# A change to a kernel

A Trainium2 kernel in raw Bass. Each change is traced through the code before it is run; then its result is given, and at the end why.

## The inputs

From the reference program:

~~~python
D_MODEL = 1024
BATCH = 1
SEQ = 256
DEPTH = 1
GRID_W = 64
D_MIX = D_MODEL
EPS = 1e-6
CONV_W = 256
CONV_K = 3
NA_HEADS = 4
NA_DH = 64
NA_W = NA_HEADS * NA_DH
NA_KH = 8
NA_KW = 16
GDN_HEADS = 4
GDN_DK = 128
GDN_DV = 128
GDN_W = GDN_HEADS * GDN_DV
GDN_CONV_K = 3
GDN_CHUNK = 64
GDN_QKV = 2 * GDN_HEADS * GDN_DK + GDN_W
IN_SPLITS = (CONV_W, CONV_W, CONV_W, NA_W, NA_W, NA_W, GDN_QKV, GDN_W, 2 * GDN_HEADS, 2 * GDN_HEADS)
D_IN = 3 * CONV_W + 3 * NA_W + GDN_QKV + GDN_W + 4 * GDN_HEADS
N_GROUPS = 4
EXPERTS_PER_GROUP = 8
N_EXPERTS = N_GROUPS * EXPERTS_PER_GROUP
TOP_K = 2
D_EXPERT = 512
MOE_BLOCK = 256
GLA_HEADS = 4
GLA_DK = 64
GLA_DV = 128
GLA_RANK = 16
GLA_TAU = 16.0
GLA_CHUNK = 64
MOBA_HEADS = 8
MOBA_HD = 64
MOBA_BLOCK = 256
MOBA_TOPK = 3
MOBA_QCHUNK = 64
ROPE_THETA = 10000.0
MIX_WIDTH = GLA_HEADS * GLA_DV + MOBA_HEADS * MOBA_HD
IN_WIDTH = sum(IN_SPLITS_2)
PEER_HEADS = 8
PEER_NKEYS = 128
PEER_N = PEER_NKEYS * PEER_NKEYS
PEER_QDIM = 256
def setup_inputs(seed=0):
    out = dict(first_inputs(seed))
    for name, value in second_inputs(seed + 1).items():
        if name != "x":
            out[name + "_2"] = value
    return out
def setup_inputs(seed=0):
    import zlib
    import numpy as np
    out = dict(_drawn_inputs(seed))
    spreads = {}
    factors = {'norm_mix_w': 4.188,
     'norm_ffn_w': 3.7,
     'na_rpb': 7.917,
     'gdn_a_log': 2.82,
     'gdn_norm_w': 8.0,
     'router_group_b': 8.0,
     'router_expert_b': 28.648,
     'norm1_w_2': 3.247,
     'gla_b_alpha_2': 3.115,
     'gla_out_norm_w_2': 6.069,
     'moba_q_norm_w_2': 8.0,
     'moba_k_norm_w_2': 8.0,
     'mix_scale_2': 16.398,
     'norm2_w_2': 64.0,
     'peer_w_query_2': 3.62,
     'peer_subkeys_2': 3.635,
     'peer_u_2': 4.283,
     'peer_v_2': 3.717}
    for name, (base, spread) in spreads.items():
        noise = np.random.default_rng([zlib.crc32(name.encode()), seed]).standard_normal(out[name].shape)
        drawn = base * np.exp(spread * noise) if base else spread * noise
        out[name] = __import__('jax').numpy.asarray(drawn.astype(out[name].dtype))
    for name, factor in factors.items():
        out[name] = (out[name] * factor).astype(out[name].dtype)
    return out
~~~

## The kernel

This version passes the check below. Parts that the changes do not touch are left out, as marked.

~~~python
from contextlib import ExitStack
import numpy as np
import concourse.bass as bass
from concourse import mybir
F32 = mybir.dt.float32
U32 = mybir.dt.uint32
ALU = mybir.AluOpType
ACT = mybir.ActivationFunctionType
AX = mybir.AxisListType
P = 128
T = 256
TT = T // P
D = 1024
# ... lines 14 to 19 left out
ROW_W, N_ROWS = 64, T // 64
# ... lines 21 to 25 left out
N_EXP, N_GRP, EPG = 32, 4, 8
# ... lines 27 to 33 left out
RING = 6
# ... lines 35 to 78 left out
def window_bias(rpb):
    tok = np.arange(T)
    row, col = tok // ROW_W, tok % ROW_W
# ... lines 82 to 89 left out
def head_jobs():
    jobs = [("xT0", 4, "D"), ("xT1", 5, "D"), ("xT2", 6, "A"), ("xT3", 7, "A"), ("ada0", 0, "D"), ("ada2", 1, "D"),
# ... lines 92 to 140 left out
    add("ad7", "A")
    add("bc6", "D")
    add("uB0", "A")
    add("uB1", "A")
# ... lines 145 to 147 left out
    jobs += [("yT0", 4, "A"), ("yT1", 5, "A")]
    return jobs
# ... lines 150 to 159 left out
HEAD_TILES = ([("ada", n, f"ada{n}", n) for n in (0, 2)] + [("in", 4, "k1", 4)]
# ... lines 161 to 168 left out
class Jobs:
    def __init__(self, jobs, ops=(), banks=8):
        self.banks = banks
        self.names = [name for name, _ in jobs]
        self.engine = dict(jobs)
        self.at = {name: i for i, (name, _) in enumerate(jobs)}
        self.ops = dict(ops)
        assert len(self.at) == len(jobs)
    def bank(self, name):
        return self.at[name] % self.banks
# ... lines 179 to 183 left out
    def before(self, name):
        return self.names[self.at[name] - self.banks] if self.at[name] >= self.banks else None
def expert_jobs():
    jobs = [("g00", "D"), ("g01", "D")]
    for p in range(PAIRS):
        jobs += [(f"a{p}", "A"), (f"b{p}", "D")]
        if p < PAIRS - 1:
            jobs += [(f"g{p + 1}0", "D"), (f"g{p + 1}1", "D")]
        jobs.append((f"at{p}", "D"))
        if p:
            jobs += [(f"sc{p - 1}{n}", "D") for n in range(4)]
        jobs.append((f"pt{p}", "D"))
        jobs += [(f"y{p}0", "D"), (f"y{p}1", "D")]
    return jobs + [(f"sc{PAIRS - 1}{n}", "D") for n in range(4)]
LATE_QUERIES = ((0, 2), (1, 0), (1, 1), (1, 2), (0, 3), (1, 3))
STEPS = 5
def block2_jobs():
    def some(eng, *names):
        return [(name, eng) for name in names]
    jobs = some("A", "nT00") + some("D", "nT01") + some("A", "pq0", "pk0") + some("D", "sr0", "gr0", "gqk0")
    jobs += some("A", "nT10") + some("D", "nT11") + some("A", "pv0", "al0", "gvv0") + some("D", "qT0", "kT0")
    jobs += some("A", "ggt0") + some("D", "s00", "s01", "s02", "s03") + some("A", "pq1", "pk1") + some("D", "sr1")
# ... lines 206 to 215 stand in the diff
MID = Jobs([("w00", "D"), ("w01", "D"), ("w10", "D"), ("w11", "D"), ("h00", "A"), ("h01", "D"), ("h10", "A"),
            ("h11", "D"), ("lg", "D"), ("rk", "D")], ops=[("rk", 2)])
BLK2 = Jobs(block2_jobs(), ops=[(f"{n}{t}", 2) for n in ("pq", "pk", "al") for t in range(TT)]
            + [(f"go{t}{p}", 3) for t in range(TT) for p in range(2)] + [(f"s1{g}", 2) for g in range(4)]
            + [(f"{n}T{t}0", 4) for n in "nx" for t in range(TT)], banks=6)
# ... lines 221 to 241 stand in the diff
            + [(i, 1) for i in range(n - 8, n)])
PICKS = batches(16 * TT * PH)
UV_PLAN = uv_plan(16 * TT * PH)
UV_TURN = [sum(UV_PLAN[m][0] == UV_PLAN[i][0] for m in range(i + 1)) for i in range(len(UV_PLAN))]
B2_LAST = ("pq1", "pk1", "gqk1", "pv1", "gvv1", "ggt1")
PAIRS = N_EXP // 2
# ... lines 248 to 255 left out
    def wait(self, more=0):
# ... lines 257 to 259 left out
def two_blocks(nc, io):
    ctx = ExitStack()
    with ctx:
        def sb(name, shape, dt=F32):
            return ctx.enter_context(nc.sbuf_tensor(name, shape, dt))
        def sem(name):
            return ctx.enter_context(nc.semaphore(name))
        ring = sb("ring", [P, RING, 4096])
        x = sb("x", [P, TT, D])
        hT = sb("hT", [P, KC, T])
        mod = sb("mod", [P, 4, D])
# ... lines 271 to 275 left out
        work = sb("work", [P, WORK])
# ... lines 277 to 279 left out
        def W(at, *shape):
            n = 1
            for s in shape:
                n *= s
            assert at + n <= WORK
            v = work[:, at:at + n]
            if len(shape) == 2:
                v = v.rearrange("p (a b) -> p a b", a=shape[0])
            if len(shape) == 3:
                v = v.rearrange("p (a b c) -> p a b c", a=shape[0], b=shape[1])
            return v
# ... lines 291 to 306 left out
        part = W(7712, 2, 512)
# ... lines 308 to 334 left out
        act_d = W(8960, 4, T)
# ... lines 336 to 348 left out
        elm = R(TT, N_EXP)
# ... lines 350 to 375 left out
        kst = W(14336, TT, LH, LDK)
        st = [None] + [W(14848 + 256 * c, LH // 2, LDV) for c in range(3)]
        sc = [W(4096, AH, P), W(4096, AH, T)]
        pT = [W(1024, AH, P), W(2048, AH, 2, P)]
# ... lines 380 to 386 stand in the diff
        N_ROUTE, N_STEP = TT * NG, TT * PH
        cand = W(10240, 2, 16, 16)
        oh = W(10752, 2, 16, 16)
        sv = W(11264, 4, 16)
# ... lines 391 to 399 left out
        gates = W(11680, N_ROUTE, 2, 16)
# ... lines 401 to 446 left out
        ps = [ctx.enter_context(nc.psum_tensor(f"ps{i}", [P, 512], F32)) for i in range(8)]
        landed = [sem(f"landed{i}") for i in range(RING)]
        w_used = sem("w_used")
# ... lines 450 to 465 left out
        head_landed = [sem(f"head_landed{i}") for i in range(RING)]
# ... lines 467 to 514 left out
        s_done = sem("s_done")
        s_free = sem("s_free")
# ... lines 517 to 531 left out
        b2 = sem("b2")
        b2_d = sem("b2_d")
        b2_a = sem("b2_a")
# ... lines 535 to 538 left out
        tok_ready = sem("tok_ready")
# ... lines 540 to 551 left out
        uv_landed = [sem(f"uv_landed{i}") for i in range(UV_PLACES)]
# ... lines 553 to 561 left out
        N_HEAD = len(HEAD_TILES) + 2
        N_MOE = 3 * N_EXP
        tiles2 = [io["w_in_2"][n, :, :] for n in range(6)]
        tiles2 += [io["w_out_2"][n, :, :] for n in range(2)]
        tiles2 += [io["peer_w_query"][n, :, :] for n in range(4)]
# ... lines 567 to 573 stand in the diff
                return uv_own[place - 12]
            return ring[:, (3 + place // 2) % RING, place % 2 * 2 * D:place % 2 * 2 * D + 2 * D]
        def u_row(i):
            return uv_rows(i)[:, 0:D]
# ... lines 578 to 580 left out
        def _(sp):
# ... lines 582 to 586 left out
            def head_tile(i):
                kind, n, _, sl = HEAD_TILES[i]
                before = [k for k in range(i) if HEAD_TILES[k][3] == sl]
                if before:
                    sp.wait_ge(hd, HEAD_AT[HEAD_TILES[before[-1]][2]] + 1)
# ... lines 592 to 613 left out
            sp.dma_start(mod[:, :, :].rearrange("p a d -> p (a d)"), io["b_ada"][:, 2 * D:6 * D].to_broadcast([P, 4 * D]))\
# ... lines 615 to 617 left out
            for n in range(2):
                sp.wait_ge(hd, HEAD_AT[("ad5", "ad6")[n]] + 1)
                sp.dma_start(ring[:, (N_HEAD - 2 + n) % RING, :], io["w_out"][n, :, :]).then_inc(head_landed[1 + n], 16)
            def expert_tile(e, l, sl):
                v = io[("expert_w1", "expert_w3", "expert_w2")[l // 2]]
                sp.dma_start(ring[:, sl, :], v[e, :, :]).then_inc(landed[sl], 16)
            sp.wait_ge(hd, HEAD_AT["ad7"] + 1)
            expert_tile(1, 3, (N_HEAD + 3) % RING)
            sp.wait_ge(hd, HEAD_AT["oB1"] + 1)
            sp.wait_ge(gdn_done, 1)
            for l in range(3):
                expert_tile(l % 2, l, (N_HEAD + l) % RING)
            for l in range(4, 6):
                sp.wait_ge(w_used, l - 3)
                expert_tile(l % 2, l, (N_HEAD + l) % RING)
            with sp.Fori(1, N_EXP // 2) as i:
                for l in range(6):
                    sp.wait_ge(w_used, i * 6 + (l - 3))
                    expert_tile(i * 2 + l % 2, l, (N_HEAD + l) % RING)
            for i in range(len(tiles2)):
                n2 = N_HEAD + N_MOE + i
                if i < RING:
                    sp.wait_ge(w_used, N_MOE + i - 3)
                else:
                    sp.wait_ge(b2, BLK2.done(B2_LAST[i - RING]))
                sp.dma_start(ring[:, n2 % RING, :], tiles2[i]).then_inc(landed[n2 % RING], 16)
# ... lines 644 to 650 left out
        def _(act):
# ... lines 652 to 672 left out
            for g in (2, 3):
                act.activation(hT[:, 2 * g:2 * g + 2, :], halves(done(f"xT{g}")), ACT.Copy).then_inc(ev_a, 1)
# ... lines 675 to 708 left out
            act.sem_inc(gab_act, 1)
# ... lines 710 to 730 left out
            act.sem_inc(gab_act, 1)
# ... lines 732 to 756 left out
            def ada_row(i):
                act.activation(part[:, i % 2, :], done(f"ad{i}")[:, :], ACT.Copy).then_inc(ev_a, 1)
# ... lines 759 to 796 left out
            for t in range(TT):
                root(t)
                act.wait_ge(mid, MID.done(f"h{t}0"))
                act.activation(hT[:, 0:4, t * P:(t + 1) * P], heads_of(ps[MID.bank(f"h{t}0")]), ACT.Copy).then_inc(mid_a, 1)
# ... lines 801 to 805 left out
            many = act.value_load(flag[0:1, 0:1], min_val=0, max_val=1)
            with act.If(many == 0):
                for p in range(PAIRS):
# ... lines 809 to 811 left out
                    act.activation(sil, ps[FAST.bank(f"a{p}")][:, :], ACT.Silu).then_inc(f_a, 1)
            with act.Else():
                with act.Fori(0, N_EXP // 2) as i:
                    for u in range(2):
                        for c in range(2):
                            act.wait_ge(s_done, i * 16 + (8 * u + c + 1))
                            act.activation(sil_d[:, 2 * c:2 * c + 2, :],
                                           ps[c][:, :].rearrange("p (a b) -> p a b", a=2), ACT.Silu).then_inc(s_act, 1)
            def bdone(name):
                act.wait_ge(b2, BLK2.done(name))
# ... lines 822 to 845 left out
            def gla_log(t):
# ... lines 847 to 851 left out
                act.wait_ge(b2_a, BLK2.taken(f"al{t}"))
# ... lines 853 to 873 left out
            def gla_out(t):
# ... lines 875 to 881 left out
                act.wait_ge(b2_a, BLK2.taken(f"go{t}1"))
                act.activation(o_rs[:, 4 * t:4 * t + 4], o_ms[:, 4 * t:4 * t + 4], ACT.Sqrt, scale=1.0 / LDV,
                               bias=eps).then_inc(o_rt, 1)
            def query(t, g):
                move(qp[t][g], f"q{t}{g}", four)
            def key_scores(t, g):
                act.wait_ge(s2_ready, t + 1)
                move(scores[t][g], f"sc{t}{g}", four, scale=rstd[:, 4 + t:5 + t])
# ... lines 890 to 920 left out
            move(hT[:, 0:4, 0:P], "yT00", four)
            gla_exps(1)
            turned_in(1)
# ... lines 924 to 936 stand in the diff
                act.activation(gates_of, gates_of, ACT.Exp).then_inc(e_act, 1)
            def applied(first, last):
                for b, (i, size) in enumerate(PICKS):
                    if not first <= i < last:
                        continue
                    s, k0 = i // 16, i % 16
                    act.wait_ge(dotted, i + size)
                    act.activation(gel[:, s, k0:k0 + size], dots[:, s, k0:k0 + size], ACT.Gelu).then_inc(gelu_done, 1)
                    if i == 16:
                        exp_gates(gates[:, 1], 3)
                    if i % 32 == 12 and i > 32 and i // 32 + 1 < N_ROUTE:
                        exp_gates(gates[:, i // 32 + 1], i // 32 + 3)
                    act.wait_ge(w_ready, b + 1)
                    for k in range(k0, k0 + size):
                        if i + k - k0 > 3:
# ... lines 952 to 962 stand in the diff
                applied(at, turn)
                query(t, g)
                applied(turn, turn + 2)
                key_scores(t, g)
                at = turn + 2
            applied(at, 16 * N_STEP)
        @block.tensor
        def _(pe):
            j = [0]
            w = [0]
            head = [0]
            def hbank(name):
                assert HEAD[head[0]][0] == name, (HEAD[head[0]], name)
                before = head_before(name)
                if before:
                    evacuated(before)
                return ps[HEAD[head[0]][1]]
            def evacuated(name):
                pe.wait_ge(ev_d if HEAD[HEAD_AT[name]][2] == "D" else ev_a, head_evacuated(name))
            def hfull(ins):
                ins.then_inc(hd, 1)
                head[0] += 1
# ... lines 985 to 989 left out
            def head_empty(bank):
                evacuated([m for m, b, _ in HEAD if b == bank][-1])
            def mid_taken(name):
                pe.wait_ge(mid_d if MID.engine[name] == "D" else mid_a, MID.taken(name))
            def feature_major(b, at, wt, c0, n, last_of_tile=False):
                for k in range(KC):
                    last = pe.matmul(b[0:n, at:at + T], wt[:, k, c0:c0 + n], hT[:, k, :],
                                     start=(k == 0), stop=(k == KC - 1))
                return last
            def token_major(b, at, t, wt, c0, n):
                for k in range(KC):
                    last = pe.matmul(b[:, at:at + n], hT[:, k, t * P:(t + 1) * P], wt[:, k, c0:c0 + n],
                                     start=(k == 0), stop=(k == KC - 1))
                return last
            def condition(b, wt):
                for k in range(KC):
                    q = 32 * (k % 4)
                    last = pe.matmul(b[q:q + 32, :], cond_z[:, k, :], wt[:, k, :], start=(k < 4), stop=(k >= 4),
                                     tile_position=(0, q), skip_group_check=True)
                return last
            def warm(n, bank=3):
                for _ in range(n):
                    pe.matmul(ps[bank][:, 0:P], ident, ident, start=True, stop=True)
            pe.wait_ge(in_first, 16)
            pe.wait_ge(h_ready, 1)
            for g in range(4):
                b = hbank(f"xT{g}")
# ... lines 1017 to 1076 left out
            for name, n in (("q", 3), ("v", 5)):
                wt = head_tile("in", n)
# ... lines 1079 to 1084 left out
            wt = head_tile("in", 1)
# ... lines 1086 to 1096 left out
            wt = head_tile("in", 2)
# ... lines 1098 to 1117 left out
            for t in range(TT):
# ... lines 1119 to 1129 left out
                if t == 0:
                    wt = head_tile("in", 0)
# ... lines 1132 to 1135 left out
            wt = head_tile("in", 6)
# ... lines 1137 to 1259 left out
            for t in range(TT):
                for n in range(2):
                    head_empty(MID.bank(f"w{t}{n}"))
# ... lines 1263 to 1266 left out
            assert head[0] == len(HEAD)
# ... lines 1268 to 1271 left out
            for n in range(2):
                pe.wait_ge(mid, MID.done(f"w1{n}"))
                pe.sem_inc(w_used, 1)
            evacuated("bc7")
            pe.wait_ge(in_tail2, 16)
            mid_taken("w10")
            mid_taken("w00")
            for t in range(TT):
                pe.wait_ge(h_ready, 2 + t)
                for g in range(2):
                    b = ps[MID.bank(f"h{t}{g}")]
# ... lines 1283 to 1286 left out
                warm(8 if t == 0 else 3, MID.bank("w10"))
                mid_taken(f"h{t}0")
                mid_taken(f"h{t}1")
                last = token_major(ps[MID.bank("lg")], 36 * t, t, tail_w, 0, 36)
            last.then_inc(mid, 1)
            warm(20, MID.bank("w10"))
            pe.wait_ge(mid, MID.done("lg"))
            pe.sem_inc(tail_used, 1)
            pe.wait_ge(masks_ready, 1)
            mid_taken("w01")
            b = ps[MID.bank("rk")]
# ... lines 1298 to 1307 left out
            def fbank(name):
                assert FAST.at[name] == fj[0], name
                fj[0] += 1
                if FAST.before(name):
                    taken(FAST.before(name))
                return ps[FAST.bank(name)]
            def expert_tile(p, l, cols=512):
                m = 6 * p + l
                pe.wait_ge(landed[(N_HEAD + m) % RING], 16 * (m // RING + 1))
                return slot(N_HEAD + m, cols)
            def gathered(p):
                pe.wait_ge(p_ready, p + 1)
                for g in range(2):
                    b = fbank(f"g{p}{g}")
                    for c in range(4):
                        k = 4 * g + c
                        for t in range(TT):
                            last = pe.matmul(b[:, c * P:(c + 1) * P], h_tok[:, t, k * P:(k + 1) * P],
                                             pm[:, t, :], start=(t == 0), stop=(t == TT - 1))
# ... lines 1327 to 1337 stand in the diff
                    for k in range(KC):
                        for u in range(2):
                            last = pe.matmul(b[u * CAP:(u + 1) * CAP, :], xeT[:, k, u * CAP:(u + 1) * CAP], wt[u][:, k, :],
                                             start=(k == 0), stop=(k == KC - 1), skip_group_check=True)
                            if k == 0 and u == 0 and (l or p):
                                last.then_inc(w_used, 2)
                    last.then_inc(f_done, 1)
                def scattered(p):
                    taken(f"y{p}1")
                    for t in range(TT):
                        for n in range(2):
# ... lines 1349 to 1354 stand in the diff
                    first_layer(p, "b", 2)
                    if p < PAIRS - 1:
                        gathered(p + 1)
                    b = fbank(f"at{p}")
                    taken(f"b{p}")
                    for c in range(4):
                        last = pe.transpose(b[:, c * P:(c + 1) * P], act_p[:, c * P:(c + 1) * P], ident)
                        if c == 0 and p == PAIRS - 1:
                            last.then_inc(w_used, 2)
# ... lines 1364 to 1371 left out
                    for n in range(2):
                        b = fbank(f"y{p}{n}")
                        wt = [expert_tile(p, 4 + u, 1024) for u in range(2)]
                        for c in range(4):
                            for u in range(2):
                                last = pe.matmul(b[u * CAP:(u + 1) * CAP, :], actT[:, c, u * CAP:(u + 1) * CAP],
                                                 wt[u][:, c, n * 512:(n + 1) * 512],
                                                 start=(c == 0), stop=(c == 3), skip_group_check=True)
                        last.then_inc(f_done, 1)
                pe.wait_ge(f_done, FAST.done(f"y{PAIRS - 1}1"))
# ... lines 1382 to 1417 stand in the diff
            def bbank(name):
                assert BLK2.at[name] == bn[0], (BLK2.names[bn[0]], name)
                bn[0] += 1
                if BLK2.before(name):
                    btaken(BLK2.before(name))
                return ps[BLK2.bank(name)]
            def b2_tile(i):
                m = N_MOE + i
                pe.wait_ge(landed[(N_HEAD + m) % RING], 16 * (m // RING + 1))
                return slot(N_HEAD + m)
            def to_features(name, t, src):
                for g in range(2):
                    b = bbank(f"{name}{t}{g}")
                    for c in range(4):
                        k = 4 * g + c
                        last = pe.transpose(b[:, c * P:(c + 1) * P], src[:, t, k * P:(k + 1) * P], ident)
                    last.then_inc(b2, 1)
            def projected(name, t, i):
                b = bbank(f"{name}{t}")
                token_major(b, 0, t, b2_tile(i), 0, 512).then_inc(b2, 1)
            def features_of(t, b, at, wt, c0, n):
                for k in range(KC):
                    last = pe.matmul(b[0:n, at:at + P], wt[:, k, c0:c0 + n], hT[:, k, t * P:(t + 1) * P],
                                     start=(k == 0), stop=(k == KC - 1))
                return last
            def scale_row(t):
                b = bbank(f"sr{t}")
                pe.wait_ge(s_ready, t + 1)
                pe.transpose(b[:, 0:P], rstd[:, 2 + t:3 + t].to_broadcast([P, P]), ident).then_inc(b2, 1)
            def gla_features(t):
                b = bbank(f"gr{t}")
                features_of(t, b, 0, tail_w, 0, 16).then_inc(b2, 1)
                b = bbank(f"gqk{t}")
                wt = b2_tile(2)
                for c in range(4):
                    last = features_of(t, b, c * P, wt, c * P, P)
                last.then_inc(b2, 1)
            def gla_alpha(t):
                b = bbank(f"al{t}")
                btaken(f"gr{t}")
# ... lines 1458 to 1462 left out
            def turn_qk(t):
                pe.wait_ge(roped, t + 1)
                for i, name in enumerate(("qT", "kT")):
                    b = bbank(f"{name}{t}")
# ... lines 1467 to 1469 left out
            def moba_scores(t):
                kw = (t + 1) * P
                btaken(f"qT{t}")
                btaken(f"kT{t}")
                for g in range(4):
                    b = bbank(f"s{t}{g}")
# ... lines 1476 to 1481 left out
            def moba_turned(t):
                pe.wait_ge(a_exp, AH * (t + 1))
                heads_per = 4 // (t + 1)
                for g in range(AH // heads_per):
                    b = bbank(f"p{t}{g}")
# ... lines 1487 to 1491 left out
            def moba_values(t):
                b = bbank(f"o{t}")
                for g in range(2 * (t + 1)):
                    btaken(f"p{t}{g}")
                btaken(f"pv{t}")
# ... lines 1497 to 1502 left out
            def gla_keys(t):
                pe.wait_ge(gla_op, t + 1)
                for p in range(2):
                    b = bbank(f"kst{t}{p}")
# ... lines 1507 to 1510 left out
            def gla_scores(t):
                for p in range(2):
                    b = bbank(f"at{t}{p}")
# ... lines 1514 to 1517 left out
            def gla_state(c):
                b = bbank(f"st{c}")
                btaken(f"kst{c // 2}1")
                btaken(f"gvv{c // 2}")
# ... lines 1522 to 1527 left out
            def gla_values(t):
                btaken(f"at{t}1")
                btaken(f"st{2 * t}")
                if t == 0:
                    btaken("st1")
                for p in range(2):
                    b = bbank(f"go{t}{p}")
# ... lines 1535 to 1540 left out
                                                 start=False, stop=(c == 2 * t + 1))
                    last.then_inc(b2, 1)
            def out_projected(t, n):
                btaken(f"yT{t}0")
# ... lines 1545 to 1558 stand in the diff
                    query_part(t, g, c)
            def key_scores(t, g):
                b = bbank(f"sc{t}{g}")
                btaken(f"q{t}{g}")
                pe.wait_ge(in_sub, 16)
                for c in range(4):
                    last = pe.matmul(b[:, c * P:(c + 1) * P], qp[t][g][:, c, :], subT[:, 4 * g + c, :],
                                     start=True, stop=True)
                last.then_inc(b2, 1)
            def values(first, last_):
                for i in range(first, last_):
                    t = i // (16 * PH)
                    if i == 16 * PH:
                        btaken("sc13")
                    pe.wait_ge(diag_ready, i + 1)
                    for n in range(2):
                        last = pe.matmul(ps[V_BANK[t] + n][:, :], diag[:, i % 4, :], v_row(i)[:, n * 512:(n + 1) * 512],
# ... lines 1576 to 1581 left out
            to_features("nT", 0, x)
            btaken("nT00")
            btaken("nT01")
# ... lines 1585 to 1589 left out
            to_features("nT", 1, x)
# ... lines 1591 to 1596 left out
            btaken("nT10")
            btaken("nT11")
# ... lines 1599 to 1613 left out
            pe.wait_ge(tok_ready, 1)
            to_features("yT", 0, y2)
            turn_qk(1)
            out_projected(0, 0)
            out_projected(0, 1)
            pe.wait_ge(tok_ready, 2)
            to_features("xT", 0, x)
# ... lines 1621 to 1642 stand in the diff
                    values(at, max(at, 2 * (STEPS * j + c + 1)))
                    at = max(at, 2 * (STEPS * j + c + 1))
                    if c < 4:
                        query_part(t, g, c)
                    else:
                        key_scores(t, g)
            assert bn[0] == len(BLK2.names)
            values(at, 16 * N_STEP)
        @block.gpsimd
        def _(pool):
# ... lines 1653 to 1687 left out
            pool.dma_start(mod[:, 0, :], io["norm2_w"].to_broadcast([P, D])).then_inc(in_nw3, 16)
# ... lines 1689 to 1701 left out
            for t in range(TT):
                pool.wait_ge(b2_a, BLK2.taken(f"ggt{t}"))
                pool.wait_ge(mix_scaled, 1)
                pool.tensor_tensor(ggate[:, t, :], ggate[:, t, :], nw[:, 0:512], ALU.mult).then_inc(gm_ready, 1)
            for i in range(16 * N_STEP):
# ... lines 1707 to 1710 left out
                if job == "row":
                    pool.wait_ge(row_used, 1)
                elif job:
                    pool.wait_ge(b2, BLK2.done(job))
                else:
                    pool.wait_ge(v_free, freed)
                pool.sem_inc(gathers, 1)
# ... lines 1718 to 1722 left out
        def _(dve):
# ... lines 1724 to 1732 left out
            def post(s):
                sync()
                dve.sem_inc(s, 1)
# ... lines 1736 to 1770 left out
            def b4(b):
                return b[:, :].rearrange("p (a b) -> p a b", a=4)
# ... lines 1773 to 1985 left out
            for d in range(2):
# ... lines 1987 to 1989 left out
                if d == 0:
                    dve.sem_inc(gdn_done, 1)
# ... lines 1992 to 2019 left out
            def mjob(name):
                dve.wait_ge(mid, MID.done(name))
# ... lines 2022 to 2056 left out
            dve.sem_inc(x1_ready, 1)
            features_in1(0)
            x1_norm(1)
            dve.sem_inc(nw_used, 1)
# ... lines 2061 to 2129 left out
            def selection(p):
# ... lines 2131 to 2139 left out
                dve.sem_inc(p_ready, 1)
            selection(0)
            many = dve.value_load(flag[0:1, 0:1], min_val=0, max_val=1)
# ... lines 2143 to 2184 left out
            with dve.Else():
                dve.sem_inc(s_free, 8)
# ... lines 2187 to 2193 left out
                with dve.Fori(0, N_EXP // 2) as i:
                    own.at(i * per + first)
                    f(dve.tensor_copy(g4[:, :, 0:2], G[:, :, bass.ds(i * 2, 2)]))
                    for u in range(2):
                        for c in range(2):
                            dve.wait_ge(s_act, i * 4 + (2 * u + c + 1))
                            dve.sem_inc(s_free, 1)
                        for c in range(2):
                            dve.wait_ge(s_done, i * 16 + (8 * u + 2 + c + 1))
# ... lines 2203 to 2205 left out
                            dve.sem_inc(s_free, 1)
                        for t in range(TT):
                            for n2 in range(2):
                                jb = 8 * u + 4 + 2 * t + n2
                                dve.wait_ge(s_done, i * 16 + (jb + 1))
# ... lines 2211 to 2214 left out
                                dve.sem_inc(s_free, 1)
# ... lines 2216 to 2224 left out
            dve.sem_inc(moe_done, 1)
# ... lines 2226 to 2229 left out
            def bjob(name):
                assert b_mine[bt[0]] == name, (b_mine[bt[0]], name)
                dve.wait_ge(b2, BLK2.done(name))
                return ps[BLK2.bank(name)]
            def btook(ins):
                ins.then_inc(b2_d, 1)
                bd[0] += 1
                bops[0] += 1
                if bops[0] == BLK2.ops.get(b_mine[bt[0]], 1):
                    bt[0] += 1
                    bops[0] = 0
# ... lines 2241 to 2243 left out
            def bpost(s):
                bsync()
                dve.sem_inc(s, 1)
# ... lines 2247 to 2274 left out
            def residual(t):
                dve.wait_ge(b2, BLK2.done(f"nT{t}1"))
                o(dve.scalar_tensor_tensor(x[:, t, :], x[:, t, :], rstd[:, t:t + 1], nw[:, :], ALU.mult, ALU.mult))
            def moba_sums(t):
                dve.wait_ge(b2_a, BLK2.taken(f"pk{t}"))
# ... lines 2280 to 2404 left out
            def features_in(name, t, g):
                b = bjob(f"{name}{t}{g}")
                btook(dve.tensor_copy(hT[:, 4 * g:4 * g + 4, t * P:(t + 1) * P], b4(b)))
            def scaled_in(name, t, cols):
                b = bjob(f"{name}{t}1")
                dve.wait_ge(cols_ready, 1)
                btook(dve.tensor_tensor(hT[:, 4:8, t * P:(t + 1) * P], b4(b), bc(cols[:, 4:8].unsqueeze(2), [P, 4, P]),
                                        ALU.mult))
            def out_added(t, n2):
                b = bjob(f"wo{t}{n2}")
                xs = x[:, t, n2 * 512:(n2 + 1) * 512]
                btook(dve.tensor_tensor(xs, xs, b[:, :], ALU.add))
                if n2:
                    bpost(tok_ready)
            def query_scale(t):
                rooted(4 + t)
                dve.sem_inc(s2_ready, 1)
            def query_norm(t):
                dve.wait_ge(in_nw3, 16)
                o(dve.scalar_tensor_tensor(h_tok[:, t, :], x[:, t, :], rstd[:, 4 + t:5 + t], mod[:, 0, :],
                                           ALU.mult, ALU.mult))
            def turned_p(t, g):
                b = bjob(f"p{t}{g}")
                if t == 0:
                    btook(dve.tensor_copy(pT[0][:, 4 * g:4 * g + 4, :], b4(b)))
                else:
                    btook(dve.tensor_copy(pT[1][:, 2 * g:2 * g + 2, :, :],
# ... lines 2432 to 2451 left out
            dve.sem_inc(nw_used, 1)
# ... lines 2453 to 2471 left out
            out_added(0, 1)
            scaled_in("xT", 0, cols2)
            squares(0, 4)
# ... lines 2475 to 2480 stand in the diff
                hs = range(2) if head is None else (head,)
                rows = range(2 * hs[0], 2 * hs[-1] + 2)
                hh = slice(hs[0], hs[-1] + 1)
# ... lines 2484 to 2490 left out
                if part == 0:
                    if r:
                        dve.wait_ge(b2_a, BLK2.taken(f"sc{t}{g}"))
                    for i in rows:
                        o(dve.max(sv[:, i, 0:8], src(i)))
                if part == 1:
                    for i in rows:
                        o(dve.max_index(si[:, i, 0:8], sv[:, i, 0:8], src(i)))
                if part == 2:
                    for i in rows:
                        o(dve.match_replace(src(i), sv[:, i, 0:8], src(i), NEG))
                if part == 3:
                    for i in rows:
                        o(dve.max(sv[:, i, 8:16], src(i)))
                if part == 4:
                    for i in rows:
                        o(dve.max_index(si[:, i, 8:16], sv[:, i, 8:16], src(i)))
                if part == 5:
# ... lines 2509 to 2512 left out
                if part == 6:
                    for h in hs:
                        o(dve.max(tv[:, h, 0:8], flat(h)))
                if part == 7:
                    for h in hs:
                        o(dve.max_index(ti[:, h, 0:8], tv[:, h, 0:8], flat(h)))
                if part == 8:
                    for h in hs:
                        o(dve.match_replace(flat(h), tv[:, h, 0:8], flat(h), NEG))
                if part == 9:
                    for h in hs:
                        o(dve.max(tv[:, h, 8:16], flat(h)))
                if part == 10:
                    for h in hs:
                        o(dve.max_index(ti[:, h, 8:16], tv[:, h, 8:16], flat(h)))
                if part == 11:
                    o(dve.tensor_scalar(tj[:, hh, :], ti[:, hh, :], 15, None, ALU.bitwise_and))
                    o(dve.tensor_tensor(gates[:, r, hh, :], tv[:, hh, :], bc(tv[:, hh, 0:1], [P, nh, 16]), ALU.subtract))
                    post(e_in)
                if part == 12:
                    o(dve.tensor_scalar(ti[:, hh, :], ti[:, hh, :], 4, None, ALU.logical_shift_right))
                    o(dve.tensor_copy(tjf[:, hh, :], tj[:, hh, :]))
                if part == 13:
                    o(dve.tensor_copy(tif[:, hh, :], ti[:, hh, :]))
                if part in (14, 17):
                    pos = tif if part == 14 else tjf
# ... lines 2539 to 2541 left out
                if part in (15, 18):
                    for h in hs:
                        o(dve.tensor_tensor(oh[:, h, :, :], oh[:, h, :, :],
                                            bc(sif[:, 2 * h + (part == 18), :].unsqueeze(1), [P, 16, 16]), ALU.mult))
                if part in (16, 19):
                    dst = e0 if part == 16 else e1
                    o(dve.tensor_reduce(dst[:, hh, :].rearrange("p a b -> p (a b)"),
                                        oh3[:, 16 * hs[0]:16 * hs[0] + 16 * nh, :], AX.X, ALU.add))
                if part == 20:
                    o(dve.scalar_tensor_tensor(e0[:, hh, :], e0[:, hh, :], float(PK), e1[:, hh, :], ALU.mult, ALU.add))
                if part == 21:
                    o(dve.tensor_copy(idx[:, 2 * r + hs[0]:2 * r + hs[-1] + 1, :], e0[:, hh, :]))
                    sync()
                    dve.sem_inc(idx_ready, nh)
                if part == 22:
                    dve.wait_ge(e_act, r + 2 if head is None else head + 1)
                    o(dve.tensor_reduce(gsum[:, hh], gates[:, r, hh, :], AX.X, ALU.add))
                if part == 23:
                    o(dve.reciprocal(gsum[:, hh], gsum[:, hh]))
                if part == 24:
                    o(dve.tensor_tensor(gates[:, r, hh, :], gates[:, r, hh, :], bc(gsum[:, hh].unsqueeze(2), [P, nh, 16]),
                                        ALU.mult))
            PARTS = 25
# ... lines 2565 to 2569 left out
            def weights(b):
# ... lines 2571 to 2574 left out
                dve.tensor_tensor(w_cur[:, s, k:k + size], gel[:, s, k:k + size],
                                  gates[:, s // 2, s % 2, k:k + size], ALU.mult).then_inc(w_ready, 1)
            def result(t):
                for n2 in range(2):
# ... lines 2579 to 2583 left out
                    o(dve.tensor_tensor(xs, xs, ps[V_BANK[t] + n2][:, :], ALU.add))
                    post(p_taken)
            def routes(r, first, last, head=None):
                for part in range(first, last):
                    route(r, part, head)
            bsync()
            routes(0, 0, 2, 0)
            gla_masked(1)
# ... lines 2592 to 2606 stand in the diff
                post(row_used)
            n_picks = 16 * N_STEP
            weights_after = {}
# ... lines 2610 to 2624 stand in the diff
                    bsync()
                    assert bt[0] == len(b_mine)
# ... lines 2627 to 2633 stand in the diff
                        route(r, part, head)
                elif i >= 32:
                    r, part = i // 32 + 1, i % 32
                    if r < N_ROUTE and part < PARTS:
                        route(r, part)
# ... lines 2639 to 2641 left out
def kernel(**inputs):
# ... lines 2643 to 2646 left out
    arrays = {
# ... lines 2648 to 2666 left out
        "expert_w1": by_partition(f["expert_w1"][0]).reshape(N_EXP, P, 4096),
        "expert_w3": by_partition(f["expert_w3"][0]).reshape(N_EXP, P, 4096),
        "expert_w2": by_partition(f["expert_w2"][0]).reshape(N_EXP, P, 4096),
# ... lines 2670 to 2697 left out
~~~

## The check

Each version is built for the chip and then run in the instruction-level simulator with its race detector on. The run must end, and the outputs must be finite and agree with the reference within bounds. A version can fail by a data race, a semaphore race, a deadlock, NaN or inf, wrong values, a read of memory that it has not written, or a refusal by the build. The simulator fills memory that was never written with NaN and refuses most reads of bytes that still belong to an earlier tile.

## Change 1, to the kernel above

~~~diff
--- before.py
+++ after.py
@@ -206,10 +206,10 @@
     jobs += some("A", "kst00", "kst01") + some("D", "at00", "at01", "p00") + some("A", "p01") + some("D", "gr1", "gqk1")
     jobs += some("D", "st0", "st1", "o0") + some("A", "pv1", "al1", "go00", "go01", "gvv1", "ggt1", "yT00")
     jobs += some("D", "yT01") + some("A", "qT1", "kT1") + some("D", "wo00", "wo01") + some("A", "xT00")
-    jobs += some("D", "xT01", "s10", "s11", "s12", "s13") + some("A", "q00", "kst10", "kst11")
+    jobs += some("D", "xT01", "s10", "s11", "s12", "s13", "q00") + some("A", "kst10", "kst11")
     jobs += some("D", "sc00", "at10", "at11", "p10") + some("A", "p11") + some("D", "p12") + some("A", "p13")
-    jobs += some("D", "st2", "o1") + some("A", "go10", "go11", "q01", "sc01", "yT10")
-    jobs += some("D", "yT11", "wo10", "wo11") + some("A", "xT10") + some("D", "xT11")
+    jobs += some("D", "st2", "o1") + some("A", "go10", "go11", "yT10") + some("D", "yT11", "wo10", "wo11")
+    jobs += some("A", "q01", "sc01", "xT10") + some("D", "xT11")
     for t, g in LATE_QUERIES:
         jobs += some("A", f"q{t}{g}", f"sc{t}{g}")
     return jobs
@@ -221,21 +221,23 @@
 V_BANK = (6, 0)
 def uv_plan(n):
     done = {q: 2 * (STEPS * j + 4) for j, q in enumerate(LATE_QUERIES)}
-    steps = [("q00", (13,)), ("go11", (12,)), ("yT10", (14,)), ("wo10", (0, 1)), 2, ("wo11", (2, 3)), ("row", (15,))]
+    steps = [("q00", (13,)), ("o1", (16,)), ("go11", (12,)), ("yT10", (14,)), ("wo10", (0, 1)), 2, ("wo11", (2, 3)), 5,
+             ("row", (15,))]
     for i in range(4):
         steps += [done[(1, i)], (f"q1{i}", (4 + 2 * i, 5 + 2 * i))]
     steps.append(n)
     plan, v = [], 0
     for step in steps:
         if isinstance(step, int):
-            for i in range(v, min(step, n - UV_PLACES)):
-                plan.append((plan[i][0], None, i + 1))
+            for i in range(v, step):
+                if len(plan) < n and (plan[i][0] != 16 or i < 2):
+                    plan.append((plan[i][0], None, i + 1))
             v = step
         else:
             plan += [(place, step[0], 0) for place in step[1]]
     assert len(plan) == n
     return plan
-UV_PLACES = 16
+UV_PLACES = 17
 EARLY = 64
 def batches(n):
     return ([(i, 2) for i in range(0, EARLY, 2)] + [(i, BATCH) for i in range(EARLY, n - 8, BATCH)]
@@ -380,7 +382,7 @@
         qT = [W(0, AH // 2, P), hT[:, 0:AH // 2, P:T]]
         kT = mod[:, 1, :].rearrange("p (b n) -> p b n", n=T)
         subT = mod[:, 2:4, :].rearrange("p a (c n) -> p (a c) n", n=PK)
-        qp = [[W(9216, 4, P), W(8192, 4, P), W(6656, 4, P), W(6656, 4, P)],
+        qp = [[W(9216, 4, P), W(6656, 4, P), W(6656, 4, P), W(6656, 4, P)],
               [W(7168, 4, P), W(6656, 4, P), W(7168, 4, P), W(7168, 4, P)]]
         scores = [[W(7168 if g == 0 else 4096 + 512 * g, 4, PK) for g in range(4)], [W(2048 + 512 * g, 4, PK) for g in range(4)]]
         NG = PH // 2
@@ -567,7 +569,7 @@
         def slot(i, cols=512):
             return ring[:, i % RING, :].rearrange("p (k n) -> p k n", n=cols)
         uv_own = [W(13312, 2 * D), consts[:, C_UINC:C_UINC + 2 * D], W(7680, 2 * D),
-                  mod[:, 0:2, :].rearrange("p a d -> p (a d)")]
+                  mod[:, 0:2, :].rearrange("p a d -> p (a d)"), W(2048, 2 * D)]
         def uv_rows(i):
             place = UV_PLAN[i][0]
             if place >= 12:
@@ -924,13 +926,10 @@
             features_in("xT", 0, cols2)
             root(4)
             moba_exps(1)
-            query(0, 0)
             states_in(1)
             for g in (1, 3):
                 move(pT[1][:, 2 * g:2 * g + 2, :, :], f"p1{g}", lambda b: b[:, :].rearrange("p (a k n) -> p a k n", a=2, k=2))
             gla_out(1)
-            query(0, 1)
-            key_scores(0, 1)
             move(hT[:, 0:4, P:T], "yT10", four)
             def exp_gates(gates_of, turn):
                 act.wait_ge(e_in, turn)
@@ -952,11 +951,14 @@
                             act.wait_ge(v_free, i + k - k0 - 3)
                         act.activation(diag[:, k % 4, :], ident, ACT.Copy,
                                        scale=w_cur[:, s, k:k + 1]).then_inc(diag_ready, 1)
-            for h in range(2):
-                exp_gates(gates[:, 0, h, :], h + 1)
-            applied(0, 4)
+            exp_gates(gates[:, 0, 0, :], 1)
+            applied(0, 2)
+            query(0, 1)
+            key_scores(0, 1)
             root(5)
             features_in("xT", 1, cols2)
+            exp_gates(gates[:, 0, 1, :], 2)
+            applied(2, 4)
             at = 4
             for j, (t, g) in enumerate(LATE_QUERIES):
                 turn = 2 * (STEPS * j + 4)
@@ -1327,11 +1329,40 @@
                             if p and k == 0 and t == 0:
                                 last.then_inc(w_used, 2)
                     last.then_inc(f_done, 1)
-            warm(10, MID.bank("w10"))
-            gathered(0)
+            warm(6, MID.bank("w10"))
             pe.wait_ge(flag_ready, 1)
             many = pe.value_load(flag[0:1, 0:1], min_val=0, max_val=1)
-            with pe.If(many == 0):
+            with pe.If(many == 1):
+                with pe.Fori(0, N_EXP // 2) as i:
+                    for u in range(2):
+                        for r in range(2):
+                            wi = N_HEAD + 2 * r + u
+                            pe.wait_ge(landed[wi % RING], i * 16 + 16 * ((wi - N_HEAD) // RING + 1))
+                            wt = slot(wi)
+                            for c2 in range(2):
+                                jb = 8 * u + 2 * r + c2
+                                pe.wait_ge(s_free, i * 16 + (jb + 1))
+                                b = ps[jb % 8]
+                                for c in range(2):
+                                    last = feature_major(b, c * T, wt, (2 * c2 + c) * P, P)
+                                last.then_inc(s_done, 1)
+                        wi = N_HEAD + 4 + u
+                        pe.wait_ge(landed[wi % RING], i * 16 + 16 * ((wi - N_HEAD) // RING + 1))
+                        wt = slot(wi, 1024)
+                        pe.wait_ge(s_free, i * 16 + (8 * u + 4 + 8))
+                        for t in range(TT):
+                            for n in range(2):
+                                jb = 8 * u + 4 + 2 * t + n
+                                pe.wait_ge(s_free, i * 16 + (jb + 1))
+                                for c in range(4):
+                                    last = pe.matmul(ps[jb % 8][:, :], act_d[:, c, t * P:(t + 1) * P],
+                                                     wt[:, c, n * 512:(n + 1) * 512], start=(c == 0), stop=(c == 3))
+                                last.then_inc(s_done, 1)
+                        if u:
+                            pe.wait_ge(s_done, i * 16 + (jb + 1))
+                            pe.sem_inc(w_used, 6)
+                pe.wait_ge(s_free, 8 + 8 * N_EXP)
+            with pe.Else():
                 def first_layer(p, name, l):
                     b = fbank(f"{name}{p}")
                     wt = [expert_tile(p, l + u) for u in range(2)]
@@ -1349,6 +1380,8 @@
                             b = fbank(f"sc{p}{2 * t + n}")
                             pe.matmul(b[:, :], pgT[:, t, :], y_sb[:, n * 512:(n + 1) * 512],
                                       start=True, stop=True).then_inc(f_done, 1)
+                warm(4, MID.bank("w10"))
+                gathered(0)
                 for p in range(PAIRS):
                     taken(f"g{p}1")
                     first_layer(p, "a", 0)
@@ -1382,36 +1415,6 @@
                 pe.sem_inc(w_used, 2)
                 scattered(PAIRS - 1)
                 taken(f"sc{PAIRS - 1}3")
-            with pe.Else():
-                with pe.Fori(0, N_EXP // 2) as i:
-                    for u in range(2):
-                        for r in range(2):
-                            wi = N_HEAD + 2 * r + u
-                            pe.wait_ge(landed[wi % RING], i * 16 + 16 * ((wi - N_HEAD) // RING + 1))
-                            wt = slot(wi)
-                            for c2 in range(2):
-                                jb = 8 * u + 2 * r + c2
-                                pe.wait_ge(s_free, i * 16 + (jb + 1))
-                                b = ps[jb % 8]
-                                for c in range(2):
-                                    last = feature_major(b, c * T, wt, (2 * c2 + c) * P, P)
-                                last.then_inc(s_done, 1)
-                        wi = N_HEAD + 4 + u
-                        pe.wait_ge(landed[wi % RING], i * 16 + 16 * ((wi - N_HEAD) // RING + 1))
-                        wt = slot(wi, 1024)
-                        pe.wait_ge(s_free, i * 16 + (8 * u + 4 + 8))
-                        for t in range(TT):
-                            for n in range(2):
-                                jb = 8 * u + 4 + 2 * t + n
-                                pe.wait_ge(s_free, i * 16 + (jb + 1))
-                                for c in range(4):
-                                    last = pe.matmul(ps[jb % 8][:, :], act_d[:, c, t * P:(t + 1) * P],
-                                                     wt[:, c, n * 512:(n + 1) * 512], start=(c == 0), stop=(c == 3))
-                                last.then_inc(s_done, 1)
-                        if u:
-                            pe.wait_ge(s_done, i * 16 + (jb + 1))
-                            pe.sem_inc(w_used, 6)
-                pe.wait_ge(s_free, 8 + 8 * N_EXP)
             bn = [0]
             def btaken(name):
                 pe.wait_ge(b2_d if BLK2.engine[name] == "D" else b2_a, BLK2.taken(name))
@@ -1545,14 +1548,15 @@
                 btaken(f"yT{t}1")
                 b = bbank(f"wo{t}{n}")
                 token_major(b, 0, t, b2_tile(6 + n), 0, 512).then_inc(b2, 1)
-            qbank = {}
             def query_part(t, g, c):
+                name = f"q{t}{g}"
                 if c == 0:
-                    qbank[t, g] = bbank(f"q{t}{g}")
+                    btaken(BLK2.before(name))
                     btaken(f"xT{t}0")
                     btaken(f"xT{t}1")
-                last = features_of(t, qbank[t, g], c * P, b2_tile(8 + g), c * P, P)
+                last = features_of(t, ps[BLK2.bank(name)], c * P, b2_tile(8 + g), c * P, P)
                 if c == 3:
+                    bbank(name)
                     last.then_inc(b2, 1)
             def query(t, g):
                 for c in range(4):
@@ -1621,22 +1625,29 @@
             moba_scores(1)
             query(0, 0)
             gla_keys(1)
+            warm(4, V_BANK[0] + 1)
             key_scores(0, 0)
             gla_scores(1)
+            warm(6, V_BANK[0] + 1)
             moba_turned(1)
             gla_state(2)
+            warm(6, V_BANK[0] + 1)
             moba_values(1)
             gla_values(1)
-            query(0, 1)
-            key_scores(0, 1)
+            query_part(0, 1, 0)
+            query_part(0, 1, 1)
             pe.wait_ge(tok_ready, 3)
             to_features("yT", 1, y2)
+            warm(4, V_BANK[0] + 1)
             out_projected(1, 0)
             values(0, 2)
             out_projected(1, 1)
+            query_part(0, 1, 2)
+            query_part(0, 1, 3)
+            pe.wait_ge(tok_ready, 4)
+            key_scores(0, 1)
+            to_features("xT", 1, x)
             values(2, 4)
-            pe.wait_ge(tok_ready, 4)
-            to_features("xT", 1, x)
             at = 4
             for j, (t, g) in enumerate(LATE_QUERIES):
                 for c in range(STEPS):
@@ -2475,6 +2486,7 @@
             moba_scores(1)
             query_scale(0)
             query_norm(0)
+            btook(dve.tensor_copy(qp[0][0], b4(bjob("q00"))))
             btook(dve.tensor_scalar(scores[0][0], b4(bjob("sc00")), rstd[:, 4:5], None, ALU.mult))
             def route(r, part, head=None):
                 t, g = r // NG, r % NG
@@ -2592,15 +2604,16 @@
             routes(0, 2, 5, 0)
             turned_p(1, 0)
             turned_p(1, 2)
-            routes(0, 5, 11, 0)
+            routes(0, 5, 8, 0)
             gla_state(2)
+            routes(0, 8, 22, 0)
             moba_out(1)
-            routes(0, 11, 22, 0)
+            routes(0, 0, 3, 1)
             gla_out(1)
-            routes(0, 0, 5, 1)
+            routes(0, 3, 5, 1)
             features_in("yT", 1, 1)
+            routes(0, 5, 8, 1)
             routes(0, 22, PARTS, 0)
-            routes(0, 5, 12, 1)
             def row_normed():
                 query_scale(1)
                 query_norm(1)
@@ -2610,15 +2623,15 @@
             for b, (i, size) in enumerate(PICKS):
                 e_ = i if size == 1 else i + size if size == 2 else min(i + size + 1, n_picks - 8)
                 weights_after.setdefault(e_, []).append(b)
-            first_parts = [(0, part, 1) for part in range(12, PARTS)]
+            first_parts = [(0, part, 1) for part in range(8, PARTS)]
             next_parts = [(1, part, None) for part in range(PARTS)]
             for i in range(n_picks):
                 dot(i)
                 for b in weights_after.get(i, ()):
                     weights(b)
-                if i == 2:
+                if i == 1:
                     out_added(1, 0)
-                if i == 4:
+                if i == 3:
                     out_added(1, 1)
                     squares(1, 5)
                     scaled_in("xT", 1, cols2)
@@ -2627,7 +2640,7 @@
                 if i == 6:
                     row_normed()
                 if i < 7:
-                    for r, part, head in first_parts[2 * i:2 * i + 2]:
+                    for r, part, head in first_parts[3 * i:3 * i + 3]:
                         route(r, part, head)
                 elif i < 24:
                     for r, part, head in next_parts[(i - 7) * 3 // 2:(i - 6) * 3 // 2]:
~~~

### Trace

1. The diff in order.
 - Job list: q00 moves from A to D; q01 and sc01 move after wo11.
 - `uv_plan`: new place 16 gated by "o1", a new step 5, and a filter on place 16; `UV_PLACES` becomes 17.
 - `qp[0][1]` goes from column 8192 to 6656; `uv_own` gains `W(2048, 2 * D)`.
 - ACT: query(0,0) goes; exp_gates, applied, query(0,1) and key_scores(0,1) are reordered around root(5).
 - PE: the MoE If/Else is swapped and gathered(0) moves into the Else; `query_part` calls bbank at c==3; warms on bank 7; q01 is split around yT1, wo10 and wo11.
 - DVE: evacuates q00, routes are reordered, out_added fires at i==1 and 3, first_parts start at 8 with three per pick.

2. Does evacuation order match the lists? The D list runs xT01, s10..s13, q00, sc00, at10, at11, p10, p12, st2, o1, yT11, wo10, wo11, xT11. DVE runs scaled_in, moba_scores(1), q00, sc00, gla_masked, turned_p 0 and 2, gla_state(2), moba_out(1), yT11, then the adds. The A list runs xT00, kst10, kst11, p11, p13, go10, go11, yT10, q01, sc01, xT10, and ACT issues exactly that. Both agree.

3. Does PE issue match? After query(0,0) come kst1, sc00, at1, p1, st2, o1, go1, then two q01 parts that claim no job. yT1, wo10 and wo11 follow, then parts 2 and 3 with `bbank(name)`, sc01 and xT1. `bn` meets q01 right after wo11, so the assert holds.
 - Six places before q01 is go10, so `btaken(BLK2.before(name))` at c==0 frees the bank before the first write.
 - The jobs issued during the split (yT10, yT11, wo10, wo11) are q01-4 to q01-1, in other banks modulo 6.
 - Each c is a complete start/stop group in its own 128 columns. No accumulation is left open across the gap.

4. The plan by hand. Indices 0..5 are places 13, 16, 12, 14, 0, 1. Step 2 appends 13 (freed 1) at 6 and 16 (freed 2) at 7. wo11 gives 2, 3 at 8, 9. Step 5 gives 12, 14, 0 at 10..12, freed 3, 4, 5. Row is place 15 at 13. Step 18 takes i=5..17, skipping i=7 (place 16), for indices 14..25; q10 gives 4, 5 at 26, 27. Place 16 therefore holds picks 1 and 7 only. The final step stops at `len(plan) < n`, so the assert holds; `uv_own[16 - 12]` exists.

5. Is W(2048..4096) free for place 16? `pT[1]` fills the same range (8·2·128 = 2048 columns). Its last printed reader is moba_values, whose o1 completion the pool waits on, and PE matmuls complete in order by the Trainium skill's TensorE page. `scores[1][0]` begins at 2048 and is written by ACT after sc10. PE issues sc10 at j=1, c=4, after `values(at, 20)`, so pick 7 has been dotted and multiplied by then. Both ends close.

6. `qp[0][0]` is 9216..9728, inside place 14 (7680..9728). Place 14 waits for yT10, which PE issues after sc00 read it. `qp[0][1]` at 8192 would now be live past that gather; at 6656..7168 it lies outside place 14. q02 also uses 6656, but ACT writes it after q02 completes, which follows sc01 on PE. Earlier or scratch users of 6656 are left out and cannot be judged.

7. q00 on DVE: PE's key_scores(0,0) waits `btaken("q00")`, now b2_d, and DVE evacuates q00 before waiting for sc00. PE's gla_keys in between preceded sc00 before as well. The copy reads PSUM and writes SBUF, legal for VectorE. No cycle.

8. Does the pick loop block?
 - Before the loop DVE does part 11 of head 0 (e_in 1). ACT moves yT10, then exp_gates 1; PE's yT1 needs tok_ready 3 from gla_out(1), earlier on DVE. Part 22 of head 0 comes after features_in yT11, so e_act 1 arrives.
 - i=0: first_parts 8..10. i=1: out_added(1,0), then parts 11..13, posting e_in 2.
 - i=2: weights(0), since e_ = 0+2. That releases ACT's applied(0,2) and PE's values(0,2), so wo11 can finish.
 - i=3: out_added(1,1) takes wo11, tok_ready reaches 4. PE's q01 parts and sc01 need ACT's query(0,1), which follows applied(0,2). xT1 then completes and scaled_in returns.
 - i=4: weights(1) needs gelu of picks 2 and 3; ACT gets there after root(5) (squares at i=3), xT10 and exp_gates 2 (e_in 2 from i=1). Part 22 at i=4 needs e_act 2, raised before that.
 Every wait has an earlier producer.

9. Gathers: dot(6) needs v_free 1, given by values(0,2); row_normed at i==6 releases row for index 13. dot(10) and dot(11) need v_free 3 and 4 from batch 1, weighted at i=4. dot(12) needs 5: batch 2 is weighted at 6. dot(25) needs 18: batch (16,2) is weighted at 18. Index 26 needs q10, issued after values up to 18. After 58 sixteen places circulate, as place 16 is retired. Part 22 of r=1 falls at i=22; part 11 at i=14 posts e_in 3, and ACT exponentiates at pick 16. first_parts has 17 entries against 21 slots.

10. Branch swap: flag is read with bounds 0..1, so `many == 1` is the complement of ACT's `many == 0`. gathered(0) now runs only in the fast branch, whose consumers live in the matching branches; with p=0 it raises no w_used. DVE's selection(0) precedes its branch, so p_ready is there. The slow branch merely loses two unevacuated groups; s_free still guards its banks.

11. Warms on bank 7: the 6-bank rotation uses 0..5; the MoE exit waits for its last evacuations. values(0,2) comes later on the same queue. Nothing else reads bank 7 meanwhile. hT columns P:T are rewritten only after wo11 completes, while the q01 parts read columns 0:P.

12. Weighing: no fault appears in the printed lines. The riskiest new access is the gather into W(2048..4096), closed by the "o1" wait and, at its end, by the values preceding sc10. The residual doubt is the hidden use of 2048..4096 and 6656..7168. The forecast is a pass.

Verdict before the run: it passes the check (chance of passing: 77 in 100).

### Result

The version passed the check.

## Why change 1 passed

A near version failed with a data race:

~~~text
RaceCondition: Single-core race (core 0)
WRITE(work) without proper synchronization with prior op WRITE(work) that updates uv_landed14 to 16, but this WRITE only waited on uv_landed14 >= 0. The prior op is SDMA packets on SWDGE queue 0 (qPoolDynamic) engines 0,1,2,3,4,5,6,7,8,9,10,11,12,13,14,15 (#19 on engine 0).
Prior Instruction I-6430 :  PL DMACopy out=[dt.float32@work_set+7680:[[15664, 128], [1, 2048]]] in=[dt.float32@peer_uv_d_set:[[2048, 16384], [1, 2048]], dt.uint32@work_set+11939:[[15664, 128], [1, 1]], R[Pool_last_index_6428]] queue=qPoolDynamic mode=Copy oob_is_err=True cce_op=AluOpType.bypass single_packet=False ant_dge_precooked=False  update:S[uv_landed14]+=16
[cut]
~~~

From that version to this one:

~~~diff
--- before.py
+++ after.py
@@ -383,5 +383,5 @@
         kT = mod[:, 1, :].rearrange("p (b n) -> p b n", n=T)
         subT = mod[:, 2:4, :].rearrange("p a (c n) -> p (a c) n", n=PK)
-        qp = [[W(9216, 4, P), W(8192, 4, P), W(6656, 4, P), W(6656, 4, P)],
+        qp = [[W(9216, 4, P), W(6656, 4, P), W(6656, 4, P), W(6656, 4, P)],
               [W(7168, 4, P), W(6656, 4, P), W(7168, 4, P), W(7168, 4, P)]]
         scores = [[W(7168 if g == 0 else 4096 + 512 * g, 4, PK) for g in range(4)], [W(2048 + 512 * g, 4, PK) for g in range(4)]]
~~~

The narrowest place is `qp[0][1]`. Place 14 is `W(7680, 2 * D)`, columns 7680 to 9728, and the plan gates its first gather by `("yT10", (14,))`. The change moves `query(0, 1)` on the ACT queue from before `move(hT[:, 0:4, P:T], "yT10", four)` to after `applied(0, 2)`. So the q01 write and its sc01 read now follow the event that opens place 14.

At `W(8192, 4, P)`, columns 8192 to 8704, that write would fall inside the gather's destination with no wait on `uv_landed14`. `W(6656, 4, P)` ends at 7168, 512 columns below place 14, so the overlap is gone.

The near version differs in that entry alone. Its message names the gather I-6430, `work_set+7680`, 2048 columns, updating `uv_landed14`, and a later WRITE that "only waited on uv_landed14 >= 0". The second instruction is cut, but the repair moves only `qp[0][1]`, whose printed writer is ACT's `query(0, 1)`. The old order finished sc01 on PE before yT10, which protected 8192.

The deciding rule comes from the message: a write that follows a DMA into the same columns must be ordered after that DMA's completion. The DMA skill page likewise gives the full completion count as the sign that data has landed. In the passing version disjoint columns make that wait unnecessary.

On a chip. No chip run of this version is shown, and a pass in the simulator leaves that open.

The trace in hindsight. The forecast was right. Step 6 decided it: "`qp[0][1]` at 8192 would now be live past that gather", which the near run bears out.

Two steps hold a false statement, 8 and 11. Step 8 says "PE's q01 parts and sc01 need ACT's query(0,1)"; only sc01 does, through `btaken(f"q{t}{g}")`, while the q01 parts wait for go10 and xT0 and are what ACT's query(0,1) waits for. The order without a cycle still holds. Step 11 says "hT columns P:T are rewritten only after wo11 completes". ACT's `move(hT[:, 0:4, P:T], "yT10", four)` rewrites part of them before wo10. The conclusion stands, because the q01 parts read columns 0:P.

Step 12 ranks the gather into 2048..4096 as riskiest; the near run failed at place 14. The doubt in steps 6 and 12 over hidden users of 6656..7168 and 2048..4096 rested on left-out lines; the pass settles it for the simulator. Step 2 also leaned on the left-out body of `states_in`.

To carry over. When a change moves a buffer's write past the event that opens a DMA into overlapping columns, compare the two column ranges and require disjointness, a write ordered after that DMA's completion and after the last use of the data it brought, or a later event to open the DMA, one that follows the write and its last read.
